# A change to a kernel

A Trainium2 kernel in raw Bass. Each change is traced through the code before it is run; then its result is given, and at the end why.

## The inputs

From the reference program:

~~~python
D_MODEL = 1024
BATCH = 1
SEQ = 1024
DEPTH = 1
GRID_W = 64
CTX_LEN = 256
D_SSD = D_MODEL
SSD_HEADDIM = 64
SSD_HEADS = D_SSD // SSD_HEADDIM
SSD_GROUPS = 4
SSD_HEADS_PER_GROUP = SSD_HEADS // SSD_GROUPS
SSD_STATE = 128
CONV_W = 5
CHUNK = 128
CONV_DIM = D_SSD + 2 * SSD_GROUPS * SSD_STATE
D_FOURIER = D_MODEL // 2
FOURIER_GROUPS = 4
FOURIER_CH = D_FOURIER // FOURIER_GROUPS
D_MIX = D_SSD + D_FOURIER
D_PROJ = D_SSD + CONV_DIM + 2 * SSD_HEADS + D_FOURIER
N_EXPERT_GROUPS = 4
EXPERTS_PER_GROUP = 8
N_EXPERTS = N_EXPERT_GROUPS * EXPERTS_PER_GROUP
TOP_K_INNER = 2
D_EXPERT = D_MODEL // 2
EXPERT_BLOCK = 128
EPS = 1e-6
SSM_WIDTH = D_MODEL // 2
SSM_GROUP_CH = 16
SSM_GROUPS = SSM_WIDTH // SSM_GROUP_CH
SSM_STATE = 64
SGU_WIDTH = D_MODEL // 2
SGU_HEADS = 8
SGU_HEAD_DIM = SGU_WIDTH // SGU_HEADS
SGU_CHUNK = 128
IN_WIDTH = SSM_WIDTH + 2 * SGU_WIDTH
N_GROUPS = 4
N_EXPERTS_2 = N_GROUPS * EXPERTS_PER_GROUP
TOP_K = 2
D_FF_EXPERT = D_MODEL // 2
def setup_inputs(seed=0):
    out = dict(first_inputs(seed))
    for name, value in second_inputs(seed + 1).items():
        if name != "x":
            out[name + "_2"] = value
    return out
def setup_inputs(seed=0):
    import zlib
    import numpy as np
    out = dict(_drawn_inputs(seed))
    spreads = {}
    factors = {}
    for name, (base, spread) in spreads.items():
        noise = np.random.default_rng([zlib.crc32(name.encode()), seed]).standard_normal(out[name].shape)
        drawn = base * np.exp(spread * noise) if base else spread * noise
        out[name] = jnp.asarray(drawn.astype(out[name].dtype))
    for name, factor in factors.items():
        out[name] = (out[name] * factor).astype(out[name].dtype)
    return out
~~~

## The kernel

This version passes the check below. Parts that the changes do not touch are left out, as marked.

~~~python
from contextlib import ExitStack
import concourse.bass as bass
from concourse import mybir
P = 128
D = 1024
SEQ = 1024
T = SEQ // P
J = D // P
N_EXPERTS = 32
SB = 64
PAIR = P + SB
NPAIR = 32
# ... lines 13 to 29 left out
def moe_phase(nc, tag, x_in, mod, norm_w, w_rg, b_rg, w_re, b_re, w_gate, w_up, w_down, final_w, x_out, yrows, pool_dma):
# ... lines 31 to 36 left out
    NE, NG = w_gate.shape[0], w_re.shape[0]
# ... lines 38 to 41 left out
    with ExitStack() as ctx:
# ... lines 43 to 55 left out
        with ExitStack() as c2:
# ... lines 57 to 89 left out
            sg = sb2("sg", [P, T])
# ... lines 91 to 142 left out
                def _(sp):
                    for t in range(T):
                        sp.dma_start(X[:, t, :], x_t[t]).then_inc(s_x[t], 16)
                    for t in range(T):
                        sp.wait_ge(s_xs, t + 1)
                        sp.dma_start(xr_t[t], xs[:, t, :]).then_inc(s_st, 16)
                    sp.wait_ge(s_blk, 1)
                    sp.dma_start(blk_dram.rearrange("o (i k) -> (o i) k", k=4), ids[0:NPAIR, :]).then_inc(s_st, 16)
                    sp.wait_ge(s_blk, 2)
                    sp.dma_start(slot_tok.rearrange("(a b) o -> a (b o)", b=SB), tab[:, :]).then_inc(s_st, 16)
                    sp.wait_ge(s_st, 16 * (T + 2))
# ... lines 154 to 229 left out
                    def link(ins):
                        n[0] += 1
                        ins.then_inc(s_d, 1)
                        v.wait_ge(s_d, n[0])
# ... lines 234 to 358 left out
        with ExitStack() as c2:
# ... lines 360 to 366 left out
            s_row = sem("row")
# ... lines 368 to 373 left out
            s_out = sem("out")
# ... lines 375 to 377 left out
                def _(pool):
                    for t in range(T):
                        if t >= GA:
                            pool.wait_ge(s_cm, t - GA + 1)
                        pool.indirect_dma_start(ya[:, t, :], None, yrows,
                                                bass.IndirectOffsetOnAxis(ap=pos1[:, t:t + 1], axis=0)).then_inc(s_ga[t % GA], 16)
                        pool.indirect_dma_start(yc[:, t, :], None, yrows,
                                                bass.IndirectOffsetOnAxis(ap=pos2[:, t:t + 1], axis=0)).then_inc(s_ga[t % GA], 16)
# ... lines 386 to 388 left out
                    def link(ins):
                        n[0] += 1
                        ins.then_inc(s_v, 1)
                        v.wait_ge(s_v, n[0])
# ... lines 393 to 411 left out
                def _(act):
                    for t in range(T + 1):
                        if t < T:
                            act.wait_ge(s_ga[t % GA], 32 * (t // GA + 1))
                            nc.scalar.activation(ya[:, t, :], ya[:, t, :], ACT.Copy, scale=gate1[:, t:t + 1]).then_inc(s_a, 1)
                        if t >= 1:
                            u = t - 1
                            act.wait_ge(s_cm, u + 1)
                            if u > 0:
                                act.wait_ge(s_q, u)
                            nc.scalar.activation(junk[:, :], X[:, u, :], ACT.Square, accum_out=ss[:, u:t]).then_inc(s_q, 1)
                            act.wait_ge(s_k, u + 1)
                            nc.scalar.activation(rstd[:, u:t], ss[:, u:t], ACT.Sqrt).then_inc(s_sd, 1)
                @block.sync
                def _(sp):
                    sp.dma_start(g2row[:, :], mod[5 * D:6 * D].partition_broadcast(P)).then_inc(s_row, 16)
                    sp.dma_start(frow[:, :], final_w.partition_broadcast(P)).then_inc(s_row, 16)
                    for t in range(T):
                        sp.wait_ge(s_f, t + 1)
                        sp.dma_start(out_t[t], X[:, t, :]).then_inc(s_out, 16)
                    sp.wait_ge(s_out, 16 * T)
def expert_pairs(nc, tag, weights, xr_dram, slot_tok, blk_dram, yrows, ident, s_idx, s_xb, sem):
    w_gate, w_up, w_down = weights
    NE, NF = w_gate.shape[0], w_gate.shape[2]
    JF = NF // P
    HF = NF // 2
    WF = J // 2 * NF
    assert WF == JF // 2 * D and D == 2 * NF
    with ExitStack() as ctx:
# ... lines 441 to 444 left out
        w_a = [sb(f"wa{p}", [P, WF]) for p in range(6)]
        w_b = [sb(f"wb{p}", [P, WF]) for p in range(6)]
# ... lines 447 to 473 left out
        with nc.Block() as block:
            @block.sync
            def _(sp):
                n = pairs(sp)
                sp.sem_inc(s_used, 12)
                with sp.Fori(0, n) as i:
# ... lines 480 to 487 left out
                    for p in (4, 5):
                        sp.wait_ge(s_used, 12 * i + p + 5)
                        sp.dma_start(w_a[p][:, :], piece(e_a, p)).then_inc(s_wa[p], 16)
                    for p in (4, 5):
                        sp.wait_ge(s_used, 12 * i + p + 7)
                        sp.dma_start(w_b[p][:, :], piece(e_b, p)).then_inc(s_wb[p], 16)
# ... lines 494 to 654 left out
class Chain:
    def __init__(self, engine, semaphore):
        self.engine, self.semaphore, self.n = engine, semaphore, 0
    def __call__(self, ins):
        self.n += 1
        ins.then_inc(self.semaphore, 1)
        self.engine.wait_ge(self.semaphore, self.n)
NQ4, CG = 4, 32
def mod_phase(nc, rows, w, b, out):
    G3 = out.shape[1] // 512 // NQ4
    n_r = len(rows)
    R = 6
    with ExitStack() as ctx:
        cs = ctx.enter_context(nc.sbuf_tensor("mod_c", [P, n_r, J], F32))
        sg = ctx.enter_context(nc.sbuf_tensor("mod_s", [P, n_r, J], F32))
        row = ctx.enter_context(nc.sbuf_tensor("mod_r", [P, G3, 512], F32))
        ring = ctx.enter_context(nc.sbuf_tensor("mod_ring", [P, R, NQ4, 512], F32))
        acc = ctx.enter_context(nc.psum_tensor("mod_acc", [P, G3, 512], F32))
        s_w = [ctx.enter_context(nc.semaphore(f"mod_w{r}")) for r in range(R)]
        s_c, s_b, s_silu, s_mm, s_row, s_out = (ctx.enter_context(nc.semaphore(f"mod_{k}"))
                                                for k in ("c", "b", "silu", "mm", "row", "out"))
        steps = [(g, j) for g in range(G3) for j in range(J)]
        w_v = w.rearrange("(p j) n -> p j n", j=J)
        with nc.Block() as block:
            @block.sync
            def _(sp):
                for i, (g, j) in enumerate(steps):
                    if i >= R:
                        sp.wait_ge(s_mm, i - R + 1)
                    sp.dma_start(ring[:, i % R, :, :].rearrange("p q n -> p (q n)"),
                                 w_v[:, j, g * NQ4 * 512:(g + 1) * NQ4 * 512]).then_inc(s_w[i % R], 16)
            @block.scalar
            def _(act):
                for r, src in enumerate(rows):
                    act.dma_start(cs[:, r, :], src.rearrange("(p j) -> p j", j=J)).then_inc(s_c, 16)
                b_v = b.rearrange("(g q n) -> q g n", q=NQ4, n=512)
                for q in range(NQ4):
                    act.dma_start(row[q * CG:q * CG + n_r, :, :], b_v[q].partition_broadcast(n_r)).then_inc(s_b, 16)
                act.wait_ge(s_c, 16 * n_r)
                nc.scalar.activation(sg[:, :, :], cs[:, :, :], ACT.Silu).then_inc(s_silu, 1)
                act.wait_ge(s_row, NQ4 * G3)
                o_v = out.rearrange("r (g q n) -> q r g n", q=NQ4, n=512)
                for q in range(NQ4):
                    act.dma_start(o_v[q], row[q * CG:q * CG + n_r, :, :]).then_inc(s_out, 16)
                act.wait_ge(s_out, 16 * NQ4)
            @block.tensor
            def _(pe):
                pe.wait_ge(s_silu, 1)
                for i, (g, j) in enumerate(steps):
                    pe.wait_ge(s_w[i % R], 16 * (i // R + 1))
                    for q in range(NQ4):
                        last = nc.tensor.matmul(acc[q * CG:q * CG + n_r, g, :], sg[:, :, j], ring[:, i % R, q, :],
                                                start=(j == 0), stop=(j == J - 1))
                    last.then_inc(s_mm, 1)
            @block.vector
            def _(v):
                v.wait_ge(s_b, 16 * NQ4)
                for g in range(G3):
                    v.wait_ge(s_mm, J * (g + 1))
# ... lines 714 to 739 stand in the diff
        for k, (_, w, _, out) in enumerate(parts):
            n = w.shape[1] // 512 // NQ4
            o_v = out.rearrange("r (g q n) -> q r g n", q=NQ4, n=512)
            for q in range(NQ4):
                sp.dma_start(o_v[q], row[q * CG:q * CG + 1, n0:n0 + n, :]).then_inc(s_out, 16)
            n0 += n
        sp.wait_ge(s_out, 16 * NQ4 * len(parts))
    def silu(act):
        for k, part in enumerate(parts):
            act.dma_start(cs[:, k, :], part[0].rearrange("(p j) -> p j", j=J)).then_inc(s_c, 16)
        act.wait_ge(s_z, 1)
        n0 = 0
        for k, (_, w, b, _) in enumerate(parts):
            n = w.shape[1] // 512 // NQ4
            b_v = b.rearrange("(g q n) -> q g n", q=NQ4, n=512)
            for q in range(NQ4):
                act.dma_start(row[q * CG:q * CG + 1, n0:n0 + n, :], b_v[q:q + 1]).then_inc(s_b, 16)
            n0 += n
        act.wait_ge(s_c, 16 * len(parts))
        nc.scalar.activation(sg[:, :, :], cs[:, :, :], ACT.Silu).then_inc(s_silu, 1)
    def products(pe, first, last_step):
        for i in range(first, last_step):
            n, k, g, j = steps[i]
            if i == 0:
                pe.wait_ge(s_silu, 1)
            pe.wait_ge(s_w[i % R], 16 * (i // R + 1))
            if j == 0 and n >= 2:
                pe.wait_ge(s_row, n - 1)
            for q in range(NQ4):
                last = nc.tensor.matmul(acc[q * CG:q * CG + 1, n % 2, :], sg[:, k, j:j + 1], ring[:, i % R, q, :],
                                        start=(j == 0), stop=(j == J - 1))
            last.then_inc(s_mm, 1)
    def finish(v, n):
        if n == 0:
# ... lines 774 to 780 stand in the diff
TT = T + NC
C0 = SEQ + 4
OUTW = C0 + NC * P
PADW = OUTW + CW - 1
def mixer1_in(nc, x_t, c_t, mod, norm1, w_v, conv_w, conv_b, ssd_norm, dt_bias, a_log, ident, masks, cwb, bT, cT,
# ... lines 786 to 804 left out
    with ExitStack() as ctx:
        def sb(name, shape, dt_=F32):
            return ctx.enter_context(nc.sbuf_tensor(f"xp_{name}", shape, dt_))
        def sem(name):
            return ctx.enter_context(nc.semaphore(f"xp_{name}"))
# ... lines 810 to 815 left out
        to = sb("to", [P, 4, 4, P])
# ... lines 817 to 822 left out
        steps = sb("steps", [P, 8, TT, 2 * H])
        draw, mag, u, w1, c1, lg, dt, da = (steps[:, n] for n in range(8))
        zrow = steps[:, :, :, :].rearrange("p n t h -> p (n t h)")[:, 8 * TT * 2 * H - D:]
        assert 4 * TT * 2 * H >= D
# ... lines 827 to 834 left out
        acc = ctx.enter_context(nc.psum_tensor("xp_acc", [P, 4, 512], F32))
# ... lines 836 to 844 left out
        s_hi, s_lo, s_mm, s_ev, s_pad, s_cv, s_ch, s_xc, s_tq, s_te, s_link = (
# ... lines 846 to 850 left out
        with nc.Block() as block:
            @block.gpsimd
            def _(pool):
                nc.gpsimd.memset(ONE[:, :], 1.0).then_inc(s_one, 1)
                nc.gpsimd.memset(zrow, 0.0).then_inc(s_zr, 1)
                pool.wait_ge(s_one, 1)
                for tile, op, sign in ((ident, ALU.is_equal, 1), (LE_, ALU.is_ge, 1), (GT, ALU.is_gt, -1),
                                       (GE, ALU.is_ge, -1), (LT, ALU.is_gt, 1)):
                    nc.gpsimd.affine_select(out=tile[:, :], in_=ONE[:, :], compare_op=op, fill=0.0, base=0,
                                            pattern=[[sign, P]], channel_multiplier=-sign).then_inc(s_mask, 1)
# ... lines 861 to 904 left out
            def _(pe):
# ... lines 906 to 914 left out
                def product(n, g):
# ... lines 916 to 927 left out
                    last.then_inc(s_mm, 1)
# ... lines 929 to 988 left out
            def _(act):
# ... lines 990 to 993 left out
                def drain(n, g):
                    i, (a, w) = at[n, g], PARTS[g]
                    act.wait_ge(s_mm, i + 1)
# ... lines 997 to 1191 left out
def ssd_scan(nc, masks, ident, xs_dram, b_dram, bT, cT, eend, etot, acs, lnd, a_dram, d_skip, z_dram, y_dram, ssq):
# ... lines 1193 to 1204 left out
    R = 3
    with ExitStack() as ctx:
# ... lines 1207 to 1232 left out
        s_z = [sem(f"z{r}") for r in range(2)]
        s_yd = [sem(f"yd{r}") for r in range(2)]
        s_in, s_b, s_r, s_e, s_ea, s_sq, s_xe, s_h, s_cbm, s_gm, s_yo, s_y, s_cb, s_o, s_st, s_dg, s_q, s_v, s_qe = (
# ... lines 1236 to 1239 left out
        with nc.Block() as block:
            @block.sync
            def _(sp):
# ... lines 1243 to 1267 left out
                for k in range(NK):
# ... lines 1269 to 1271 left out
                    for r in range(2):
                        sp.dma_start(ea[r * HD:(r + 1) * HD, :, :],
                                     a_dram[q, c].rearrange("(m r) l -> r m l", r=2)[r].partition_broadcast(HD)).then_inc(s_b, 16)
# ... lines 1275 to 1277 left out
                    if k in nth:
# ... lines 1279 to 1281 left out
                        sp.dma_start(zb[:, n % 2, :, :], z_dram[:, :, tok(k)]).then_inc(s_z[n % 2], 16)
# ... lines 1283 to 1288 left out
            def _(pe):
# ... lines 1290 to 1297 left out
                def products(k):
# ... lines 1299 to 1350 left out
            def _(act):
# ... lines 1352 to 1373 left out
                for k in range(NK):
                    act.wait_ge(s_b, 32 * (k + 1))
# ... lines 1376 to 1385 left out
            def _(v):
# ... lines 1387 to 1427 left out
                for k in range(NK):
# ... lines 1429 to 1441 left out
                    if k in nth:
                        v.wait_ge(s_dg, k + 1)
                        n = nth[k]
                        v.wait_ge(s_z[n % 2], 16 * (n // 2 + 1))
# ... lines 1446 to 1454 left out
def fourier(nc, f_dram, fh, fl, w_four, dft, rot, mod_parts):
    C = 512
    with ExitStack() as ctx:
        def sb(name, shape):
            return ctx.enter_context(nc.sbuf_tensor(f"fo_{name}", shape, F32))
        def ps(name, shape):
            return ctx.enter_context(nc.psum_tensor(f"fo_{name}", shape, F32))
        def sem(name):
            return ctx.enter_context(nc.semaphore(f"fo_{name}"))
# ... lines 1464 to 1469 left out
        bb = sb("bb", [P, 2, T, C])
        p_w = ps("w", [P, G, 2, P])
        p_u = ps("u", [P, 2, G, 2, P])
        p_f = ps("f", [P, 2, G, P])
# ... lines 1474 to 1480 stand in the diff
                mod_clear(pool)
            @block.sync
            def _(sp):
                sp.dma_start(tab[:, :, :], dft).then_inc(s_in, 16)
                sp.dma_start(wf[:, :, :], w_four.rearrange("g c d -> c g d")).then_inc(s_in, 16)
                sp.dma_start(rt[:, :, :, :], rot).then_inc(s_in, 16)
                sp.dma_start(fT[:, :, :], f_dram).then_inc(s_f, 16)
                mod_load(sp)
                mod_store(sp)
            @block.tensor
            def _(pe):
# ... lines 1492 to 1495 left out
                last.then_inc(s_w, 1)
                pe.wait_ge(s_cw, 1)
                pe.wait_ge(s_f, 16)
                for t in range(T):
# ... lines 1500 to 1505 left out
                    mod_products(pe, t, t + 1)
                mod_products(pe, T, 3 * T)
                pe.wait_ge(s_g, 1)
                for k2 in range(T):
                    if k2 >= 2:
                        pe.wait_ge(s_ol, k2 - 1)
                    for g in range(G):
                        for a in range(2):
# ... lines 1514 to 1520 stand in the diff
                for t in range(T):
                    act.wait_ge(s_u, t + 1)
                    nc.scalar.activation(ab[:, 0, t, :].rearrange("p (g c) -> p g c", g=G), p_u[:, t % 2, :, 0, :], ACT.Copy).then_inc(s_ev, 1)
                    nc.scalar.activation(ab[:, 1, t, :].rearrange("p (g c) -> p g c", g=G), p_u[:, t % 2, :, 1, :], ACT.Copy,
                                         scale=-1.0).then_inc(s_ev, 1)
                for k2 in range(T):
                    act.wait_ge(s_o, k2 + 1)
                    nc.scalar.activation(fh[:, :, k2::T], p_f[:, k2 % 2, :, :], ACT.Copy).then_inc(s_oe, 1)
            @block.vector
            def _(v):
                link = Chain(v, s_v)
                v.wait_ge(s_w, 1)
# ... lines 1533 to 1546 left out
                mod_finish(v, 0)
# ... lines 1548 to 1562 left out
                mod_finish(v, 1)
# ... lines 1564 to 1569 left out
                link(last)
                nc.vector.tensor_copy(ab[:, re, :, :], bb[:, re, :, :])
                nc.vector.tensor_scalar(ab[:, im, :, :], bb[:, im, :, :], -1.0, None, ALU.mult).then_inc(s_g, 1)
                mod_finish(v, 2)
                for k2 in range(T):
# ... lines 1575 to 1583 stand in the diff
    s_hi, s_lo = (ctx.enter_context(nc.semaphore(f"{tag}_{k}")) for k in ("hi", "lo"))
# ... lines 1585 to 1595 stand in the diff
            nc.scalar.activation(high, value(u), ACT.Copy).then_inc(s_hi, 1)
    def vector(v):
        for u, (_, high, low) in enumerate(units):
            v.wait_ge(s_hi, u + 1)
            nc.vector.tensor_tensor(low, value(u), high.bitcast(F32), ALU.subtract).then_inc(s_lo, 1)
    return sync, scalar, vector, s_lo, raw
def mix_out(nc, tag, ph, pl, part, w_parts, x_rows, gate, out_rows, R=2):
    K = ph.shape[1]
    with ExitStack() as ctx:
        wh = ctx.enter_context(nc.sbuf_tensor(f"{tag}_wh", [P, K, D], F32R))
        wl = ctx.enter_context(nc.sbuf_tensor(f"{tag}_wl", [P, K, D], F32R))
        grow = ctx.enter_context(nc.sbuf_tensor(f"{tag}_grow", [P, D], F32))
        acc = ctx.enter_context(nc.psum_tensor(f"{tag}_acc", [P, 4, D], F32))
        s_g = ctx.enter_context(nc.semaphore(f"{tag}_sg"))
        s_x = [ctx.enter_context(nc.semaphore(f"{tag}_sx{r}")) for r in range(2)]
        s_mm, s_t, s_y = (ctx.enter_context(nc.semaphore(f"{tag}_{k}")) for k in ("mm", "st", "sy"))
        s_o = [ctx.enter_context(nc.semaphore(f"{tag}_so{r}")) for r in range(2)]
# ... lines 1613 to 1617 left out
        split_sync, split_scalar, split_vector, s_lo, xb = split_stream(nc, ctx, f"{tag}s", units, D, R)
        with nc.Block() as block:
            @block.sync
            def _(sp):
                split_sync(sp)
                sp.dma_start(grow[:, :], gate.partition_broadcast(P)).then_inc(s_g, 16)
                sp.wait_ge(s_lo, len(units))
                for t in range(T):
                    if t >= 2:
                        sp.wait_ge(s_o[t % 2], 16 * (t // 2))
                    sp.dma_start(xb[t % 2][:, :], x_rows(t)).then_inc(s_x[t % 2], 16)
            @block.tensor
            def _(pe):
                for tp in range(T // 2):
                    if tp >= 2:
                        pe.wait_ge(s_y, 2 * (tp - 1))
                    for k in range(K):
                        if tp == 0:
                            pe.wait_ge(s_lo, len(units) // K * (k + 1))
                        for t in (2 * tp, 2 * tp + 1):
                            x_h, x_l = ph[:, k, t * P:(t + 1) * P], pl[:, k, t * P:(t + 1) * P]
                            for c in range(2):
                                o, cs = acc[:, t % 4, c * 512:(c + 1) * 512], slice(c * 512, (c + 1) * 512)
                                nc.tensor.matmul(o, x_h, wh[:, k, cs], start=(k == 0), stop=False)
                                nc.tensor.matmul(o, x_h, wl[:, k, cs], start=False, stop=False)
                                last = nc.tensor.matmul(o, x_l, wh[:, k, cs], start=False, stop=(k == K - 1))
                    last.then_inc(s_mm, 1)
            @block.vector
            def _(v):
                split_vector(v)
                v.wait_ge(s_g, 16)
                for t in range(T):
                    v.wait_ge(s_mm, t // 2 + 1)
                    nc.vector.tensor_tensor(acc[:, t % 4, :], acc[:, t % 4, :], grow[:, :], ALU.mult).then_inc(s_t, 1)
                    v.wait_ge(s_t, t + 1)
                    v.wait_ge(s_x[t % 2], 16 * (t // 2 + 1))
                    nc.vector.tensor_tensor(xb[t % 2][:, :], acc[:, t % 4, :], xb[t % 2][:, :], ALU.add).then_inc(s_y, 1)
            @block.scalar
            def _(act):
                split_scalar(act)
                for t in range(T):
                    act.wait_ge(s_y, t + 1)
                    act.dma_start(out_rows(t), xb[t % 2][:, :]).then_inc(s_o[t % 2], 16)
                for r in range(2):
                    act.wait_ge(s_o[r], 16 * len(range(r, T, 2)))
def mixer1_out(nc, tag, fh, fl, y_dram, ssq, ncol, w_y, w_f, x_rows, gate, out_rows):
    KY, KF, R, TH, RX = J, G, 4, T // 2, 3
    K = KY + KF
    korder = list(range(KY, K)) + list(range(KY))
    with ExitStack() as ctx:
        def sb(name, shape, dt_=F32):
            return ctx.enter_context(nc.sbuf_tensor(f"{tag}_{name}", shape, dt_))
        def sem(name):
            return ctx.enter_context(nc.semaphore(f"{tag}_{name}"))
# ... lines 1672 to 1676 left out
        acc = ctx.enter_context(nc.psum_tensor(f"{tag}_acc", [P, TH, D], F32))
        s_raw = [sem(f"raw{r}") for r in range(R)]
        s_x, s_o = [sem(f"sx{r}") for r in range(RX)], [sem(f"so{r}") for r in range(RX)]
        s_g, s_sd, s_rs, s_sc, s_hi, s_lo, s_k, s_mm, s_t, s_y = (
            sem(k) for k in ("sg", "sd", "rs", "sc", "hi", "lo", "k", "mm", "st", "sy"))
# ... lines 1682 to 1698 left out
        with nc.Block() as block:
            @block.sync
            def _(sp):
                for u in range(len(units)):
                    if u >= R:
                        sp.wait_ge(s_lo, u - R + 1)
                    sp.dma_start(source(u)[1], source(u)[0]).then_inc(s_raw[u % R], 16)
                    if u == R:
                        sp.dma_start(grow[:, :], gate.partition_broadcast(P)).then_inc(s_g, 16)
                for t in range(T):
                    if t >= RX:
                        sp.wait_ge(s_o[t % RX], 16 * (t // RX))
                    sp.dma_start(xb[t % RX][:, :], x_rows(t)).then_inc(s_x[t % RX], 16)
            @block.tensor
            def _(pe):
                def step(t, k):
                    if k < KY:
                        tok = slice(t % TH * P, (t % TH + 1) * P)
                        x_h, x_l = yh[:, k, tok], yl[:, k, tok]
                    else:
                        x_h, x_l = fh[:, k - KY, t * P:(t + 1) * P], fl[:, k - KY, t * P:(t + 1) * P]
                    for c in range(2):
                        cs = slice(c * 512, (c + 1) * 512)
                        o = acc[:, t % TH, cs]
                        nc.tensor.matmul(o, x_h, wh[:, k, cs], start=(k == korder[0]), stop=False)
                        nc.tensor.matmul(o, x_h, wl[:, k, cs], start=False, stop=False)
                        last = nc.tensor.matmul(o, x_l, wh[:, k, cs], start=False, stop=(k == korder[-1]))
                    return last
# ... lines 1727 to 1731 left out
                for t in range(TH, T):
# ... lines 1733 to 1737 left out
                    last.then_inc(s_mm, 1)
# ... lines 1739 to 1760 left out
            def _(v):
# ... lines 1762 to 1789 left out
                for t in range(T):
                    if t < TH:
                        v.wait_ge(s_k, K)
                    else:
                        v.wait_ge(s_mm, t - TH + 1)
# ... lines 1795 to 1798 left out
def mixer1_phase(nc, x, ctx_in, mod, norm1, w_in, conv_w, conv_b, dt_bias, a_log, d_skip, ssd_norm, w_four, w_out,
# ... lines 1800 to 1808 left out
    with ExitStack() as top:
        ident = top.enter_context(nc.sbuf_tensor("x1_ident", [P, P], F32))
        ssq = top.enter_context(nc.sbuf_tensor("x1_ssq", [P, SEQ], F32))
        cwb = top.enter_context(nc.sbuf_tensor("x1_cwb", [P, (CW + 1) * 16 + J], F32))
        with ExitStack() as mid:
            def sb(name, shape):
                return mid.enter_context(nc.sbuf_tensor(f"x1_{name}", shape, F32))
# ... lines 1816 to 1821 left out
        fh, fl = (top.enter_context(nc.sbuf_tensor(f"x1_{n}", [P, G, SEQ], F32R)) for n in ("fh", "fl"))
        fourier(nc, f_dram, fh, fl, w_four, dft, rot, mod_parts)
        mixer1_out(nc, "x1o", fh, fl, y_dram, ssq, cwb[:, (CW + 1) * 16:], w_out[0:D, :].rearrange("(m p) n -> p m n", p=P),
                   w_out[D:D + G * P, :].rearrange("(g p) n -> p g n", p=P), lambda t: x_t[t], mod[0, 2 * D:3 * D], lambda t: out_t[t])
def store(nc, tag, src, dst):
    with nc.semaphore(f"{tag}_s") as s_st:
        with nc.Block() as block:
            @block.sync
            def _(sp):
                sp.dma_start(dst, src).then_inc(s_st, 16)
                sp.wait_ge(s_st, 16)
# ... lines 1833 to 1846 left out
M2 = W2 // P
SH, SHD = 8, 64
LN_EPS = 1e-5
TWO_PI = 6.283185307179586
CW1 = 6.28125
# ... lines 1852 to 1863 stand in the diff
        steps = [(m, h) for m in range(D // P) for h in range(2)]
        w_v = [w.rearrange("(m p) n -> p m n", p=P) for w in (w_a, w_b)]
        y_v = (ya_dram, yb_dram)
        def w_unit(n, k):
            return w_v[k][:, :, n * 512:(n + 1) * 512], wh[:, n, k, :, :], wl[:, n, k, :, :]
        def y_unit(k, h):
            tok = slice(h * 512, (h + 1) * 512)
            return y_v[k][:, :, tok], yh[:, k, :, tok], yl[:, k, :, tok]
# ... lines 1872 to 1901 stand in the diff
                link = Chain(v, s_v)
# ... lines 1903 to 1912 stand in the diff
                    act.dma_start(m_dram[:, m, h * 512:(h + 1) * 512], gs[:, i % 4, 0, :]).then_inc(s_o[i % 4], 16)
                for r in range(4):
                    act.wait_ge(s_o[r], 16 * len(range(r, len(steps), 4)))
def load(nc, tag, dst, src):
    with nc.semaphore(f"{tag}_s") as s_ld:
        with nc.Block() as block:
            @block.sync
            def _(sp):
                sp.dma_start(dst, src).then_inc(s_ld, 16)
                sp.wait_ge(s_ld, 16)
def mixer2_front(nc, h_t, mod, norm1, w_in, w_gate, b_gate, a_re, a_im, b_re, b_im, c_re, c_im, d_skip, log_step,
                 w_glu, b_glu, ln_g, ln_b, sgu_w, sgu_b, ident, ya_dram, yb_dram, gates):
# ... lines 1925 to 1929 left out
    wl_v = w_glu.rearrange("(k p) n -> p k n", p=P)
# ... lines 1931 to 1946 left out
    with ExitStack() as ctx:
        def sb(name, shape, dt_=F32, to=ctx):
            return to.enter_context(nc.sbuf_tensor(f"xq_{name}", shape, dt_))
        def sem(name):
            return ctx.enter_context(nc.semaphore(f"xq_{name}"))
# ... lines 1952 to 1963 left out
        acc = ctx.enter_context(nc.psum_tensor("xq_acc", [P, 4, 512], F32))
# ... lines 1965 to 1967 left out
        s_hi, s_lo, s_mm, s_ev, s_ya = (sem(k) for k in ("hi", "lo", "mm", "ev", "ya"))
# ... lines 1969 to 1985 left out
        def product(pe, n, g, x_h, x_l):
# ... lines 1987 to 1995 left out
            last.then_inc(s_mm, 1)
        def gate(act, n, g):
            i, o, m = at[n, g], 2 * (n - G0) + g, n - G0
            act.wait_ge(s_mm, i + 1)
            if o >= RO:
                act.wait_ge(s_o[o % RO], 16 * (o // RO))
            nc.scalar.activation(ob[:, o % RO, :], acc[:, i % 4, :], ACT.Sigmoid, bias=bcol[:, m:m + 1]).then_inc(s_ev, 1)
            act.wait_ge(s_ev, i + 1)
            act.dma_start(gates[m // 8][m % 8][:, g * 512:(g + 1) * 512], ob[:, o % RO, :]).then_inc(s_o[o % RO], 16)
        with ExitStack() as st:
# ... lines 2006 to 2031 left out
            s_z = [sem(f"z{r}") for r in range(2)]
# ... lines 2033 to 2036 left out
            s_w, s_l, s_bs, s_b, s_c, s_wm, s_cv, s_ca, s_cx, s_cd = (
# ... lines 2038 to 2051 left out
            with nc.Block() as block:
                @block.gpsimd
                def _(pool):
                    nc.gpsimd.memset(ones[:, :], 1.0).then_inc(s_one, 1)
                    nc.gpsimd.memset(zero, 0.0).then_inc(s_one, 1)
                    pool.wait_ge(s_one, 2)
                    for tile, op, sign in ((ident, ALU.is_equal, 1), (tril, ALU.is_ge, -1)):
                        nc.gpsimd.affine_select(out=tile[:, :], in_=ones[:, :], compare_op=op, fill=0.0, base=0,
                                                pattern=[[sign, P]], channel_multiplier=-sign).then_inc(s_mask, 1)
                    for n in range(NB + 2):
                        low(pool, n)
                @block.sync
                def _(sp):
# ... lines 2065 to 2069 left out
                    sp.dma_start(brow[2 * D // P:NR, :], b_glu.rearrange("(m p) -> m p", p=P)).then_inc(s_cin, 16)
# ... lines 2071 to 2079 left out
                    sp.dma_start(ws[:, :, :], sgu_w.rearrange("h t s -> t h s")).then_inc(s_w, 16)
                    sp.dma_start(lg[:, :], ln_g.partition_broadcast(P)).then_inc(s_l, 16)
                    sp.dma_start(lb[:, :], ln_b.partition_broadcast(P)).then_inc(s_l, 16)
# ... lines 2083 to 2085 left out
                    for r in range(2):
                        sp.dma_start(bsb[r * SHD:(r + 1) * SHD, :, :],
                                     sgu_b.rearrange("(m r) t -> r m t", r=2)[r].partition_broadcast(SHD)).then_inc(s_bs, 16)
                    for k, b in enumerate((b_re, b_im)):
                        for r in range(2):
                            sp.dma_start(bb[r * SN:(r + 1) * SN, k, :, :], b.rearrange("(q r) n h -> r n q h", r=2)[r]).then_inc(s_b, 16)
                    sp.wait_ge(s_tl, T)
                    for k, c in enumerate((c_re, c_im)):
                        for r in range(2):
                            sp.dma_start(crow[:, k, :, r * SN:(r + 1) * SN], c.rearrange("(q r) h n -> r h q n", r=2)[r]).then_inc(s_c, 16)
                    for n in range(3, NB + 2):
                        weights(sp, n)
                    for h in range(2):
                        sp.wait_ge(s_yb, T // 2 * (h + 1))
                        sp.dma_start(yb_dram[:, :, h * 512:(h + 1) * 512], uch[:, :, h * 512:(h + 1) * 512]).then_inc(s_zf, 16)
                    sp.wait_ge(s_zf, 48)
                @block.tensor
                def _(pe):
# ... lines 2104 to 2123 left out
                    def c_turned():
                        pe.wait_ge(s_c, 64)
# ... lines 2126 to 2284 left out
                        link(nc.vector.tensor_copy(phase8[0], g("cs")))
# ... lines 2286 to 2391 left out
        with ExitStack() as st:
# ... lines 2393 to 2408 left out
            gs = sa("gs", [P, W2])
# ... lines 2410 to 2431 left out
            with nc.Block() as block:
                @block.gpsimd
                def _(pool):
                    for n in range(NB + 2, NCH):
                        low(pool, n)
                @block.sync
                def _(sp):
# ... lines 2439 to 2452 left out
                    for m in range(M2):
                        sp.wait_ge(s_ya, 2 * (m + 1))
                        sp.dma_start(ya_dram[:, m, :], yo[:, m % 2, :]).then_inc(s_yo[m % 2], 16)
# ... lines 2456 to 2517 left out
                def _(act):
# ... lines 2519 to 2547 left out
                    for i, (n, g) in enumerate(order[done[NB - 1]:]):
                        if n < L0:
                            gate(act, n, g)
                        else:
                            j, k = at[n, g], 2 * (n - L0) + g
                            o = 2 * (L0 - G0) + k
                            act.wait_ge(s_mm, j + 1)
# ... lines 2555 to 2559 left out
                            nc.scalar.activation(ob[:, o % RO, :], acc[:, j % 4, :], ACT.Sigmoid, bias=bcol[:, b:b + 1]).then_inc(s_ev, 1)
# ... lines 2561 to 2568 left out
                        if i == NS2 // 2 + 1:
                            act.wait_ge(s_pb, qof["G", 0] + 1)
                            nc.scalar.activation(gs[:, :], slot(qof["G", 0]), ACT.Copy).then_inc(s_ba, 1)
# ... lines 2572 to 2578 left out
                def _(v):
# ... lines 2580 to 2586 left out
                    cs, sn = hre, him
# ... lines 2588 to 2625 left out
                    tt(z_im, z_im, cs, ALU.mult)
# ... lines 2627 to 2663 left out
                    for k in range(2 * M2):
                        m, g = k // 2, k % 2
                        n = L0 + m
                        o = 2 * (L0 - G0) + k
                        v.wait_ge(s_ev, at[n, g] + 1)
                        if m >= 2:
                            v.wait_ge(s_yo[m % 2], 16)
                        nc.vector.tensor_tensor(yo[:, m % 2, :].rearrange("p (c t) -> p t c", t=TC)[:, 4 * g:4 * g + 4, :],
# ... lines 2672 to 2678 stand in the diff
    m_dram = nc.dram_tensor("x2_m", (P, D // P, SEQ), F32, kind="Internal").ap()
    gates = nc.dram_tensor("x2_gates", (2, D // P, P, SEQ), F32, kind="Internal").ap()
    with ExitStack() as top:
# ... lines 2682 to 2688 stand in the diff
def free_semaphores(nc):
    used = list(nc.released_uncleared_semaphores)
    with nc.Block() as block:
        @block.gpsimd
        def _(pool):
            pool.sem_clear(range(min(used), max(used) + 1))
def two_blocks(nc, i, out):
    with ExitStack() as ctx:
        pool_dma = [ctx.enter_context(nc.semaphore(f"pool_dma{k}")) for k in range(2 * POOL_DMA_SEMAPHORES)]
        run_blocks(nc, i, out, pool_dma)
def run_blocks(nc, i, out, pool_dma):
    mod1 = nc.dram_tensor("mod1", (2, 6 * D), F32, kind="Internal").ap()
    yrows = nc.dram_tensor("yrows", (NPAIR * PAIR, D), F32, kind="Internal").ap()
    mod2 = nc.dram_tensor("mod2", (1, 6 * D), F32, kind="Internal").ap()
    stage = [nc.dram_tensor(f"stage{k}", (SEQ, D), F32, kind="Internal").ap() for k in range(3)]
    mod_phase(nc, [i["c"][0], i["c_ctx"]], i["w_mod"][0][:, 0:2 * D], i["b_mod"][0][0:2 * D], mod1[:, 0:2 * D])
    mixer1_phase(nc, i["x"][0], i["ctx"][0], mod1, *(i[n][0] for n in (
# ... lines 2706 to 2712 stand in the diff
    free_semaphores(nc)
# ... lines 2714 to 2720 stand in the diff
        i["norm_f_g_2"], out[0], yrows, pool_dma[POOL_DMA_SEMAPHORES:])
def kernel(**inputs):
    import numpy as _np
    import concourse.bacc as _bacc
    from concourse import mybir as _mybir
# ... lines 2726 to 2737 left out
~~~

## The check

Each version is built for the chip and then run in the instruction-level simulator with its race detector on. The run must end, and the outputs must be finite and agree with the reference within bounds. A version can fail by a data race, a semaphore race, a deadlock, NaN or inf, wrong values, a read of memory that it has not written, or a refusal by the build. The simulator fills memory that was never written with NaN and refuses most reads of bytes that still belong to an earlier tile.

## Change 1, to the kernel above

~~~diff
--- before.py
+++ after.py
@@ -714,26 +714,28 @@
                     for q in range(NQ4):
                         r = slice(q * CG, q * CG + n_r)
                         nc.vector.tensor_tensor(row[r, g, :], acc[r, g, :], row[r, g, :], ALU.add).then_inc(s_row, 1)
-def mod_tiles(nc, ctx, parts, acc):
-    R = 5
+def mod_tiles(nc, ctx, parts, acc, tag, R=5):
     groups = [(k, g) for k, part in enumerate(parts) for g in range(part[1].shape[1] // 512 // NQ4)]
     steps = [(n, k, g, j) for n, (k, g) in enumerate(groups) for j in range(J)]
     NG, ready = len(groups), J
-    cs = ctx.enter_context(nc.sbuf_tensor("mt_c", [P, len(parts), J], F32))
-    sg = ctx.enter_context(nc.sbuf_tensor("mt_s", [P, len(parts), J], F32))
-    row = ctx.enter_context(nc.sbuf_tensor("mt_row", [P, NG, 512], F32))
-    ring = ctx.enter_context(nc.sbuf_tensor("mt_ring", [P, R, NQ4, 512], F32))
-    s_w = [ctx.enter_context(nc.semaphore(f"mt_w{r}")) for r in range(R)]
-    s_z, s_c, s_b, s_silu, s_mm, s_row, s_out = (ctx.enter_context(nc.semaphore(f"mt_{k}"))
+    cs = ctx.enter_context(nc.sbuf_tensor(f"{tag}_c", [P, len(parts), J], F32))
+    sg = ctx.enter_context(nc.sbuf_tensor(f"{tag}_s", [P, len(parts), J], F32))
+    row = ctx.enter_context(nc.sbuf_tensor(f"{tag}_row", [P, NG, 512], F32))
+    ring = ctx.enter_context(nc.sbuf_tensor(f"{tag}_ring", [P, R, NQ4, 512], F32))
+    s_w = [ctx.enter_context(nc.semaphore(f"{tag}_w{r}")) for r in range(R)]
+    s_z, s_c, s_b, s_silu, s_mm, s_row, s_out = (ctx.enter_context(nc.semaphore(f"{tag}_{k}"))
                                                  for k in ("z", "c", "b", "silu", "mm", "row", "out"))
     def clear(pool):
         nc.gpsimd.memset(row[:, :, :], 0.0).then_inc(s_z, 1)
     def load(sp):
-        for i, (n, k, g, j) in enumerate(steps):
-            if i >= R:
-                sp.wait_ge(s_mm, i - R + 1)
-            sp.dma_start(ring[:, i % R, :, :].rearrange("p q n -> p (q n)"),
-                         parts[k][1].rearrange("(p j) n -> p j n", j=J)[:, j, g * NQ4 * 512:(g + 1) * NQ4 * 512]).then_inc(s_w[i % R], 16)
+        for i in range(len(steps)):
+            step(sp, i)
+    def step(sp, i):
+        n, k, g, j = steps[i]
+        if i >= R:
+            sp.wait_ge(s_mm, i - R + 1)
+        sp.dma_start(ring[:, i % R, :, :].rearrange("p q n -> p (q n)"),
+                     parts[k][1].rearrange("(p j) n -> p j n", j=J)[:, j, g * NQ4 * 512:(g + 1) * NQ4 * 512]).then_inc(s_w[i % R], 16)
     def store(sp):
         sp.wait_ge(s_row, NG)
         n0 = 0
@@ -774,7 +776,7 @@
             v.wait_ge(s_b, 16 * NQ4 * len(parts))
         v.wait_ge(s_mm, J * (n + 1))
         nc.vector.tensor_tensor(row[:, n, :], acc[:, n % 2, :], row[:, n, :], ALU.add).then_inc(s_row, 1)
-    return clear, load, store, silu, products, finish, len(steps)
+    return clear, load, step, store, silu, products, finish, len(steps)
 H, G, HD, NS, CW = 16, 4, 64, 128, 5
 HG = H // G
 NC = 256 // P
@@ -1474,7 +1476,8 @@
         s_in, s_f, s_w, s_cw, s_u, s_ev, s_v, s_g, s_o, s_oe = (sem(k) for k in ("in", "f", "w", "cw", "u", "ev", "v", "g", "o", "oe"))
         s_ol = sem("ol")
         p_m = p_w[:, :, :, :].rearrange("p (b g) a c -> p b (g a c)", b=2)
-        mod_clear, mod_load, mod_store, mod_silu, mod_products, mod_finish, n_mod = mod_tiles(nc, ctx, mod_parts, p_m)
+        mod_clear, mod_load, mod_step, mod_store, mod_silu, mod_products, mod_finish, n_mod = mod_tiles(nc, ctx, mod_parts, p_m, "mt")
+        assert n_mod == 3 * T
         with nc.Block() as block:
             @block.gpsimd
             def _(pool):
@@ -1514,7 +1517,6 @@
                             last = nc.tensor.matmul(p_f[:, k2 % 2, g, :], ab[:, a, k2, g * P:(g + 1) * P], rt[:, a, k2, :],
                                                     start=(a == 0), stop=(a == 1))
                     last.then_inc(s_o, 1)
-                    mod_products(pe, 3 * T + 2 * k2, min(n_mod, 3 * T + 2 * k2 + 2))
             @block.scalar
             def _(act):
                 mod_silu(act)
@@ -1575,9 +1577,6 @@
                     v.wait_ge(s_oe, k2 + 1)
                     nc.vector.tensor_tensor(fl[:, :, k2::T], p_f[:, k2 % 2, :, :], fh[:, :, k2::T].bitcast(F32),
                                             ALU.subtract).then_inc(s_ol, 1)
-                    if k2 == T // 2:
-                        mod_finish(v, 3)
-                mod_finish(v, 4)
 def split_stream(nc, ctx, tag, units, width, R):
     raw = [ctx.enter_context(nc.sbuf_tensor(f"{tag}_raw{r}", [P, width], F32)) for r in range(R)]
     s_raw = [ctx.enter_context(nc.semaphore(f"{tag}_raw{r}")) for r in range(R)]
@@ -1585,11 +1584,13 @@
     def value(u):
         v, shape = raw[u % R][:, :], units[u][1].shape
         return v if len(shape) == 2 else v.rearrange("p (a b) -> p a b", b=shape[2])
-    def sync(sp):
+    def sync(sp, then={}):
         for u, (src, _, _) in enumerate(units):
             if u >= R:
                 sp.wait_ge(s_lo, u - R + 1)
             sp.dma_start(value(u), src).then_inc(s_raw[u % R], 16)
+            if u in then:
+                then[u]()
     def scalar(act):
         for u, (_, high, _) in enumerate(units):
             act.wait_ge(s_raw[u % R], 16 * (u // R + 1))
@@ -1852,12 +1853,13 @@
 CW2 = 0.0019350051879882812
 CW3 = TWO_PI - CW1 - CW2
 PI_IN = 3.1415925
-def merge(nc, ya_dram, yb_dram, gates, w_a, w_b, m_dram):
+def merge(nc, ya_dram, yb_dram, gates, w_a, w_b, m_dram, mod_part):
     with ExitStack() as ctx:
         wh, wl = (ctx.enter_context(nc.sbuf_tensor(f"mg_w{n}", [P, 2, 2, M2, 512], F32R)) for n in "hl")
         yh, yl = (ctx.enter_context(nc.sbuf_tensor(f"mg_y{n}", [P, 2, M2, SEQ], F32R)) for n in "hl")
         gs = ctx.enter_context(nc.sbuf_tensor("mg_gs", [P, 4, 2, 512], F32))
-        acc = ctx.enter_context(nc.psum_tensor("mg_acc", [P, 4, 2, 512], F32))
+        acc = ctx.enter_context(nc.psum_tensor("mg_acc", [P, 3, 2, 512], F32))
+        p_m = ctx.enter_context(nc.psum_tensor("mg_mod", [P, 2, 512], F32))
         s_g = [ctx.enter_context(nc.semaphore(f"mg_g{r}")) for r in range(4)]
         s_o = [ctx.enter_context(nc.semaphore(f"mg_o{r}")) for r in range(4)]
         s_mm, s_v, s_m = (ctx.enter_context(nc.semaphore(f"mg_{k}")) for k in ("mm", "v", "m"))
@@ -1872,30 +1874,38 @@
         units = [w_unit(0, 0), y_unit(0, 0), w_unit(0, 1), y_unit(1, 0), y_unit(0, 1), y_unit(1, 1), w_unit(1, 0), w_unit(1, 1)]
         needed = {(0, 0): 2, (0, 1): 4, (1, 0): 5, (1, 1): 6, (8, 0): 7, (8, 1): 8}
         split_sync, split_scalar, split_vector, s_lo, _ = split_stream(nc, ctx, "mgs", units, M2 * 512, 3)
+        mod_clear, _, mod_step, mod_store, mod_silu, mod_products, mod_finish, n_mod = mod_tiles(nc, ctx, [mod_part], p_m, "ma", 3)
         with nc.Block() as block:
             @block.sync
             def _(sp):
-                split_sync(sp)
+                split_sync(sp, {2: lambda: mod_step(sp, 0), 3: lambda: mod_step(sp, 1), 4: lambda: mod_step(sp, 2)})
                 for i, (m, h) in enumerate(steps):
+                    if 3 + i < n_mod:
+                        mod_step(sp, 3 + i)
                     if i >= 4:
                         sp.wait_ge(s_o[i % 4], 16 * (i // 4))
                     for k in range(2):
                         sp.dma_start(gs[:, i % 4, k, :], gates[k][m][:, h * 512:(h + 1) * 512]).then_inc(s_g[i % 4], 16)
+                mod_store(sp)
+            @block.gpsimd
+            def _(pool):
+                mod_clear(pool)
             @block.tensor
             def _(pe):
                 for i, (m, h) in enumerate(steps):
                     n, c, tok = m // 4, slice((m % 4) * P, (m % 4 + 1) * P), slice(h * 512, (h + 1) * 512)
-                    if i >= 4:
-                        pe.wait_ge(s_m, i - 3)
+                    if i >= 3:
+                        pe.wait_ge(s_m, i - 2)
                     for k in range(2):
                         if (i, k) in needed:
                             pe.wait_ge(s_lo, needed[i, k])
-                        o = acc[:, i % 4, k, :]
+                        o = acc[:, i % 3, k, :]
                         for j in range(M2):
                             nc.tensor.matmul(o, wh[:, n, k, j, c], yh[:, k, j, tok], start=(j == 0), stop=False)
                             nc.tensor.matmul(o, wh[:, n, k, j, c], yl[:, k, j, tok], start=False, stop=False)
                             last = nc.tensor.matmul(o, wl[:, n, k, j, c], yh[:, k, j, tok], start=False, stop=(j == M2 - 1))
                     last.then_inc(s_mm, 1)
+                    mod_products(pe, i, i + 1)
             @block.vector
             def _(v):
                 split_vector(v)
@@ -1903,10 +1913,13 @@
                 for i, (m, h) in enumerate(steps):
                     v.wait_ge(s_mm, i + 1)
                     v.wait_ge(s_g[i % 4], 32 * (i // 4 + 1))
-                    link(nc.vector.tensor_tensor(gs[:, i % 4, :, :], acc[:, i % 4, :, :], gs[:, i % 4, :, :], ALU.mult))
+                    link(nc.vector.tensor_tensor(gs[:, i % 4, :, :], acc[:, i % 3, :, :], gs[:, i % 4, :, :], ALU.mult))
                     nc.vector.tensor_tensor(gs[:, i % 4, 0, :], gs[:, i % 4, 0, :], gs[:, i % 4, 1, :], ALU.add).then_inc(s_m, 1)
+                    if i % J == J - 1:
+                        mod_finish(v, i // J)
             @block.scalar
             def _(act):
+                mod_silu(act)
                 split_scalar(act)
                 for i, (m, h) in enumerate(steps):
                     act.wait_ge(s_m, i + 1)
@@ -2672,7 +2685,7 @@
                                                 yT[:, m, g * 512:(g + 1) * 512].rearrange("p (t c) -> p t c", c=P),
                                                 ob[:, o % RO, :].rearrange("p (t c) -> p t c", c=P), ALU.mult).then_inc(s_ya, 1)
 def mixer2_phase(nc, h_in, mod, norm1, w_in, w_gate, b_gate, a_re, a_im, b_re, b_im, c_re, c_im, d_skip, log_step,
-                 w_glu, b_glu, ln_g, ln_b, sgu_w, sgu_b, w_a, w_b, w_out, h_out):
+                 w_glu, b_glu, ln_g, ln_b, sgu_w, sgu_b, w_a, w_b, w_out, h_out, mod_part):
     h_t, out_t = (a.rearrange("(t p) d -> t p d", p=P) for a in (h_in, h_out))
     yb_dram = nc.dram_tensor("x2_yb", (P, M2, SEQ), F32, kind="Internal").ap()
     ya_dram = nc.dram_tensor("x2_ya", (P, M2, SEQ), F32, kind="Internal").ap()
@@ -2682,7 +2695,7 @@
         with nc.sbuf_tensor("x2_ident", [P, P], F32) as ident:
             mixer2_front(nc, h_t, mod, norm1, w_in, w_gate, b_gate, a_re, a_im, b_re, b_im, c_re, c_im, d_skip, log_step,
                          w_glu, b_glu, ln_g, ln_b, sgu_w, sgu_b, ident, ya_dram, yb_dram, gates)
-        merge(nc, ya_dram, yb_dram, gates, w_a, w_b, m_dram)
+        merge(nc, ya_dram, yb_dram, gates, w_a, w_b, m_dram, mod_part)
         ph, pl = (top.enter_context(nc.sbuf_tensor(f"x2_m{n}", [P, D // P, SEQ], F32R)) for n in ("h", "l"))
         mix_out(nc, "x2o", ph, pl, m_dram, [w_out.rearrange("(m p) n -> p m n", p=P)], lambda t: h_t[t], mod[2 * D:3 * D],
                 lambda t: out_t[t], R=4)
@@ -2706,7 +2719,7 @@
         "norm1", "w_in", "conv_w", "conv_b", "dt_bias", "a_log", "d_skip", "ssd_norm", "w_four", "w_out")),
         i["dft"], i["rot"], yrows, stage[0],
         [(i["c"][0], i["w_mod"][0][:, 2 * D:], i["b_mod"][0][2 * D:], mod1[0:1, 2 * D:]),
-         (i["c_2"][0], i["w_ada_2"][0], i["b_ada_2"][0], mod2)])
+         (i["c_2"][0], i["w_ada_2"][0][:, 0:2 * D], i["b_ada_2"][0][0:2 * D], mod2[:, 0:2 * D])])
     free_semaphores(nc)
     moe_phase(nc, "m1", stage[0], mod1[0], *(i[n][0] for n in (
         "norm2", "w_rg", "b_rg", "w_re", "b_re", "w_eg", "w_eu", "w_ed")), i["final_norm"], stage[1], yrows, pool_dma[:POOL_DMA_SEMAPHORES])
@@ -2714,7 +2727,7 @@
     mixer2_phase(nc, stage[1], mod2[0], *(i[n + "_2"][0] for n in (
         "norm1_g", "w_in", "w_gate", "b_gate", "ssm_a_re", "ssm_a_im", "ssm_b_re", "ssm_b_im", "ssm_c_re", "ssm_c_im",
         "ssm_d", "ssm_log_step", "w_glu", "b_glu", "sgu_ln_g", "sgu_ln_b", "sgu_w", "sgu_b", "w_branch_a", "w_branch_b",
-        "w_out")), stage[2])
+        "w_out")), stage[2], (i["c_2"][0], i["w_ada_2"][0][:, 2 * D:], i["b_ada_2"][0][2 * D:], mod2[:, 2 * D:]))
     free_semaphores(nc)
     moe_phase(nc, "m2", stage[2], mod2[0], *(i[n + "_2"][0] for n in (
         "norm2_g", "w_router_group", "b_router_group", "w_router_expert", "b_router_expert", "w1", "w3", "w2")),
~~~

### Trace

1. The diff, hunk by hunk.
- `mod_tiles` gains `tag` and `R=5`; `load` is split into `step(sp, i)`; names of `cs`, `sg`, `row`, `ring` and the semaphores take the tag.
- The return tuple gains `step`.
- `fourier` unpacks it with tag "mt" and asserts `n_mod == 3 * T`.
- `fourier` PE loses `mod_products` inside the `k2` loop.
- `fourier` vector loses `mod_finish(v, 3)` and `mod_finish(v, 4)`.
- `split_stream.sync` gains the hook `then`.
- `merge`: `acc` goes from 4 to 3 slots; new PSUM `p_m` `[P, 2, 512]`.
- `merge`: `mod_tiles(..., p_m, "ma", 3)`; SP, Pool and PE call the mod helpers; PE waits `s_m >= i - 2`, slot `i % 3`.
- `merge` vector reads `acc[:, i % 3]` and calls `mod_finish`; ACT calls `mod_silu` first.
- Callers: `fourier` computes `mod2[:, 0:2D]`, `merge` computes `mod2[:, 2D:]`.

2. Counts in `fourier`. Part 0 has 4D = 4096 columns: 4096 // 512 // 4 = 2 groups. Part 1 has 2048 columns: 1 group. NG = 3, 24 steps = 3T, so the assert holds. PE runs steps 0..7 and then 8..23. `mod_finish` 0, 1, 2 bring `s_row` to 3, which `store` awaits. The removed calls carried `s_w` and `s_row` waits for steps 24..39 and `s_mm` waits of 32 and 40; those steps no longer exist. The `s_b` wait sits in `finish(v, 0)` and stays.

3. Space in `merge`. PSUM: `acc` 3×2×512×4 = 12 KiB, `p_m` 4 KiB, together 16 KiB, all 8 banks. Each 512-column row is one bank. SBUF per partition: `wh`, `wl` 32 KiB each (2×2×4×512×4), `yh`, `yl` 32 KiB each, `gs` 16, three `raw` of 8 KiB = 24: 168 KiB. New: `ring` 3×4×512×4 = 24 KiB, `row` 2×512×4 = 4 KiB, `cs` and `sg` 32 bytes each. Total about 196 KiB against about 208 usable; `ph`, `pl` are allocated after `merge` returns and `x2_ident` is released before. It fits.

4. Counts in `merge`. The part has 4096 columns: NG = 2, `n_mod` = 16, equal to the 16 merge steps, so `mod_products(pe, i, i + 1)` stays in range. Loads: steps 0, 1, 2 by hook, steps 3..15 at i = 0..12. `s_w[i % 3]` waits are `16 * (i // 3 + 1)`: step 0 waits 16, step 7 slot 1 waits 48 (loads 1, 4, 7), step 15 slot 0 waits 96 (six loads). A refill of step s waits mod `s_mm >= s - 2`, the step s − 3 matmuls that read the slot, so one DMA per semaphore is in flight. The mod `s_mm` is its own semaphore, "ma_mm".

5. Can SP and PE lock? In `split_sync` the hooks at u = 2, 3, 4 have i < R and wait on nothing. At merge i, SP waits mod `s_mm >= i + 1`, which PE gives after merge products i. These need `s_lo` (all units are issued before the loop) and `s_m >= i - 2`, vector step i − 3, which needs the `gs` load i − 3, issued at an earlier SP trip. i = 0: PE needs no `s_m`, and of the ring only load 0. i = 7: PE needs `s_m >= 5` and ring 7, loaded at SP trip 4. `s_o` at i = 4 needs ACT store 0, which needs `s_m >= 1`. `finish(v, 0)` after i = 7 waits mod `s_mm >= 8`, which does not depend on vector step 8. ACT's `silu` waits `s_z` from Pool and its own DMAs. Every wait points backwards; no cycle.

6. The three-slot `acc`. PE step 3 overwrites slot 0 after `s_m >= 1`. That increment sits on the add of step 0, which follows `link` on the multiply that read `acc`. Step 15, slot 0, waits `s_m >= 13`, step 12, slot 0. Closed by `pe.wait_ge(s_m, i - 2)`. Group n writes bank `n % 2` of `p_m`; while vector reads bank 0 after step 7, PE writes bank 1 and `acc`. No bank is shared. The added `finish` shares no tile with the `gs` operations beside it. `row` is ordered by `s_z`, `s_b` (64) and `s_row` (2).

7. Who writes `p_m` before `finish` reads it? The writer is `matmul(acc[q * CG:q * CG + 1, n % 2, :], ...)`: partitions 0, 32, 64, 96 only. The reader is `tensor_tensor(row[:, n, :], acc[:, n % 2, :], row[:, n, :], ALU.add)`: all 128 partitions. `row` is memset for exactly this full-width read. In `fourier`, `p_m` is a view of `p_w`, whose earlier products end at `last.then_inc(s_w, 1)` before any mod product; their output slices are in lines left out. In `merge`, `p_m` is a fresh tensor "mg_mod". `clear` memsets only `row`, and no other line names `p_m`. The Trainium skill, page "PSUM — Partial Sum Buffer", states that a first matmul clears bits, not data, and leaves the data of inactive partitions of a written quadrant untouched. So 124 partitions of each bank are never written under this name. Those banks hold whatever `mixer2_front` or earlier phases left. `mod_finish(v, 0)`, after merge step 7, reads them on every schedule. Only four partitions of `row` are stored, so the values would not reach an output, but the read itself is of unwritten or foreign bytes, which the simulator refuses.

8. Readers of the moved `mod2[2D:]`. `mix_out` reads `mod[2 * D:3 * D]` after `merge`, whose `mod_store` ends with the `s_out` wait of 64; the second MoE phase comes later still. `mixer2_front` runs before `merge` and receives `mod`; the slices it reads are left out.

9. Remaining places. The matmul operands have the same forms as `products` defines: SBUF inputs, PSUM output at 32-aligned partitions, one PSUM input for vector. Twelve... corrected: 3 + 7 = 10 new semaphores join the mixer-2 phase while `fourier` keeps its count; the phase total cannot be formed from the printed lines. `mix_out` calls `split_sync(sp)` with the empty default and is unchanged.

10. Weighing. Counts, slots, waits and space close. The one fault is certain on every schedule: the 128-partition read of "mg_mod" in `finish`, of which four partitions are written. A refusal over the semaphore count would come earlier but has no printed support. The forecast is a refused read of unwritten or foreign PSUM bytes at `mod_finish(v, 0)` in `merge`; a NaN report at the same instruction is the lesser alternative.

Verdict before the run: it reads memory that it has not written, or goes out of bounds (chance of passing: 10 in 100).

### Result

The version read memory that it had not written, or went out of bounds.

~~~text
RuntimeError: Attempt to read data for psum tensor mg_mod (id: 26) accessed memory that's potentially conflicting with
  - xq_pt (line 1978, 
~~~

## Trying a fix

Step 7 found this fault. The tensor named, "mg_mod" (id 26), is the `p_m` of `merge`, and `xq_pt` is the earlier tile whose bytes the full-width read in `finish` still meets; line 1978 belongs to `xq_pt`, and the message is cut there.

~~~diff
--- before.py
+++ after.py
@@ -1906,9 +1906,12 @@
                             last = nc.tensor.matmul(o, wl[:, n, k, j, c], yh[:, k, j, tok], start=False, stop=(j == M2 - 1))
                     last.then_inc(s_mm, 1)
+                    if i == 0:
+                        pe.wait_ge(s_v, 1)
                     mod_products(pe, i, i + 1)
             @block.vector
             def _(v):
+                link = Chain(v, s_v)
+                link(nc.vector.memset(p_m[:, :, :], 0.0))
                 split_vector(v)
-                link = Chain(v, s_v)
                 for i, (m, h) in enumerate(steps):
                     v.wait_ge(s_mm, i + 1)
~~~

The memset writes all 128 partitions of both `p_m` banks before any mod product, so both full-width reads meet written bytes. It waits on nothing, so PE's `s_v >= 1` cannot lock; later `s_v` increments follow the counted one through `link`. No other engine waits on `s_v`, and no space or semaphore is added. What remains is a fault behind the refused read, in the second half of `merge` or later. Chance of passing: 88 in 100.

The patched version passed the check.

The run confirms that the full-width read of "mg_mod" was the fault and that none lay behind it in the simulator; the patched version was not run on a chip. The memset gives the unwritten partitions a value and changes no stored value, so the patch only quiets the check. The first mod product now waits for vector's memset. `finish` could instead read four slices, as `mod_phase` does, with new `s_row` counts.

## Why change 1 failed

The rule comes from the check: most reads of bytes that still belong to an earlier tile are refused, this one among them. Before the change `p_m` was a view of `p_w`, whose products ending at `last.then_inc(s_w, 1)` likely wrote it in full.

Only the checker objects (not run on a chip). The add works partition by partition, and `store` takes only `row[q * CG:q * CG + 1, ...]`.

The trace in hindsight. Step 7 decided it. The run got past the build, which settles step 3's conclusion that the tiles fit; the pass of the patched version, which adds no semaphore, settles step 9's doubt over the 10 new semaphores. The patched version keeps the waits of steps 4 to 6, and its pass settles step 8's doubt about the unprinted `mod` slices, in the simulator only. Step 3 took `M2` as 4, though `W2` is not printed. Step 7's contrast with `p_w` rested on left-out lines.

To carry over. When a helper is given a fresh tile, compare the bytes that are written under that name, partitions included, with those that each reader takes. Where the read is one that the simulator refuses, any excess needs a writer under the new name, ordered before the read, or a read cut down to what is written. A writer that also covers what the matmuls write, as this memset does, must come before the first of them.
